# A change to a kernel

A Trainium2 kernel in raw Bass. Each change is traced through the code before it is run; then its result is given, and at the end why.

## The inputs

From the reference program:

~~~python
D_MODEL = 1024
BATCH = 1
SEQ = 128
DEPTH = 2
DEC_BATCH = 1
DEC_SEQ = 512
PAST_LEN = 128
GRID_W = 64
HEAD_DIM = 64
NA_HEADS = 4
NA_WIN_ROWS = 8
NA_WIN_COLS = 16
NA_QCOLS = 16
NA_KCOLS = 32
POOL_GROUPS = 4
POOL_GW = 64
POOL_WINDOWS = (2, 4, 8, 16)
MLA_HEADS = 4
MLA_Q_RANK = 256
MLA_KV_RANK = 128
MLA_NOPE = 64
MLA_ROPE = 32
MLA_V = 64
SWA_HEADS = 4
SWA_KV_HEADS = 2
SWA_WINDOW = 128
SWA_BLOCK = 128
D_FF = 4 * D_MODEL
Q_BLOCK = 128
ROPE_THETA = 10000.0
EPS = 1e-6
NEG = -1e30
IN_SIZES = (NA_HEADS * HEAD_DIM, NA_HEADS * HEAD_DIM, NA_HEADS * HEAD_DIM,
            POOL_GROUPS * POOL_GW,
            MLA_Q_RANK, MLA_KV_RANK, MLA_ROPE,
            SWA_HEADS * HEAD_DIM, SWA_KV_HEADS * HEAD_DIM, SWA_KV_HEADS * HEAD_DIM)
IN_COLS = sum(IN_SIZES)
MIX_WIDTH = NA_HEADS * HEAD_DIM + POOL_GROUPS * POOL_GW + MLA_HEADS * MLA_V + SWA_HEADS * HEAD_DIM
kernel_name = 'hybrid_dit_parallel_heads_step'
~~~

The reference program's inputs, by name, type and shape:

~~~text
x_prompt: float32 [1, 128, 1024]
x_sample: float32 [1, 512, 1024]
cache_na_k: float32 [1, 2, 128, 4, 64]
cache_na_v: float32 [1, 2, 128, 4, 64]
cache_mla_ckv: float32 [1, 2, 128, 128]
cache_mla_kpe: float32 [1, 2, 128, 32]
cache_swa_k: float32 [1, 2, 128, 2, 64]
cache_swa_v: float32 [1, 2, 128, 2, 64]
c: float32 [1, 1024]
c_ctx: float32 [1024]
norm1: float32 [2, 1024]
norm2: float32 [2, 1024]
w_ada: float32 [2, 1024, 6144]
b_ada: float32 [2, 6144]
w_in: float32 [2, 1024, 1952]
w_out: float32 [2, 1024, 1024]
na_q_norm: float32 [2, 64]
na_k_norm: float32 [2, 64]
na_rpb: float32 [2, 4, 15, 31]
pool_w: float32 [2, 4, 64, 64]
pool_scale: float32 [2, 256]
mla_q_a_norm: float32 [2, 256]
mla_w_uq: float32 [2, 256, 384]
mla_kv_norm: float32 [2, 128]
mla_w_ukv: float32 [2, 128, 512]
mla_q_norm: float32 [2, 96]
mla_k_norm: float32 [2, 96]
swa_q_norm: float32 [2, 64]
swa_k_norm: float32 [2, 64]
swa_sink: float32 [2, 4]
mlp_w1: float32 [2, 1024, 4096]
mlp_w2: float32 [2, 4096, 1024]
~~~

## The kernel

This version passes the check below. Parts that the changes do not touch are left out, as marked.

~~~python
from contextlib import ExitStack
import numpy as np
import concourse.bass as bass
from concourse import mybir
ALU = mybir.AluOpType
ACT = mybir.ActivationFunctionType
AX_X = mybir.AxisListType.X
F32 = mybir.dt.float32
F32R = mybir.dt.float32r
P = 128
D = 1024
KC = D // P
DEPTH = 2
CTX, LAT, PAST = 128, 512, 128
NTOK = CTX + LAT
NT = NTOK // P
HALF = NTOK // 2
GRID_W = 64
ROWS = LAT // GRID_W
# ... lines 20 to 28 left out
QK = NOPE + ROPE
SCALE = HD ** -0.5
SCALE_C = QK ** -0.5
COLS = {"naq": 0, "nak": 256, "nav": 512, "pool": 768, "cq": 1024, "ckv": 1280, "swq": 1440, "swkv": 1696}
KPE = 1408
UW = 256
WU = KC * UW
GROUPS = 8
# ... lines 37 to 48 stand in the diff
NCB, QC, KCOLS = 4, 16, 32
KEY_START = [min(max(min(max(QC * b - 8, 0), GRID_W - 16), 0), GRID_W - KCOLS) for b in range(NCB)]
# ... lines 51 to 93 left out
        self.at = {s[:-1]: i for i, s in enumerate(steps)}
# ... lines 95 to 106 left out
def hybrid_kernel(nc, a, o):
# ... lines 108 to 111 left out
    trans_ix, acc_ix = Index(trans), Index(acc)
    pairs = [(l, *p) for l in range(DEPTH) for kind in "CAD" for p in attention_pairs(kind)]
    pair_at = {p: i for i, p in enumerate(pairs)}
    def signals(i, h=1):
        before = sum(2 if p[1] == "C" else 1 for p in pairs[:i])
        return before + (h + 1 if pairs[i][1] == "C" else 1)
# ... lines 118 to 123 left out
    def at(name, off, shape, dt=F32):
# ... lines 125 to 143 left out
    ones = sb("ones", [P, P])
# ... lines 145 to 158 left out
    gcol, warm = few[:, 0:2], few[:, 2:3]
# ... lines 160 to 203 left out
    st = at("st", T1, [P, 2, NT, 256])
# ... lines 205 to 219 left out
    with ctx:
        ps = ctx.enter_context(nc.psum_tensor("ps", [P, 4096], F32))
# ... lines 222 to 240 left out
        t_done, p_done, m_done, y_done = sem("t_done"), sem("p_done"), sem("m_done"), sem("y_done")
# ... lines 242 to 244 left out
        w_hi_ready, p_read, t_act, m_act = sem("w_hi_ready"), sem("p_read"), sem("t_act"), sem("m_act")
        cond_exp, ada_rows, sq_ready, sqrt_ready = sem("cond_exp"), sem("ada_rows"), sem("sq_ready"), sem("sqrt_ready")
        h_hi_ready, st_sq, st_sqrt, t_hi = sem("h_hi_ready"), sem("st_sq"), sem("st_sqrt"), sem("t_hi")
        exp_done, pt_ready, mix_hi, mixp_hi, z_hi_ready, z_relu_ready = (
            sem("exp_done"), sem("pt_ready"), sem("mix_hi"), sem("mixp_hi"), sem("z_hi_ready"), sem("z_relu_ready"))
        dve_chain = sem("dve_chain")
        w_lo_ready, t_dve, m_dve, y_read = sem("w_lo_ready"), sem("t_dve"), sem("m_dve"), sem("y_read")
# ... lines 252 to 254 left out
        h_lo_ready, st_mean, st_normed = sem("h_lo_ready"), sem("st_mean"), sem("st_normed")
        kpe_copied = sem("kpe_copied")
        max_ready, p_normed, mix_lo, x_updated = sem("max_ready"), sem("p_normed"), sem("mix_lo"), sem("x_updated")
# ... lines 258 to 271 left out
        def acc_view(i):
            b = acc_banks(i)
            return ps[:, 512 * b:512 * b + 1024].rearrange("p (a n) -> p a n", a=2)[:, :, 0:HALF]
# ... lines 275 to 299 left out
        def norm_at(l, n):
            return l * len(NORMS) + NORMS.index(n)
# ... lines 302 to 326 left out
        def mixed(k, part):
            if k in (4, 5):
                return (mixc_hi, mixc_lo)[part][:, k - 4, :]
            return (h_hi, h_lo)[part][:, k, :]
        def mixed_at(l, pair):
            kind, b, hp = pair
# ... lines 333 to 335 left out
            if kind == "A":
                dst = [mixed(chunk, p)[:, CTX:NTOK].rearrange("p (r c) -> p r c", r=ROWS)[:, :, QC * b:QC * b + QC]
# ... lines 338 to 347 left out
        def probs(i, pair):
            kind, b, _ = pair
            return (pr_c if kind == "C" else pr_a)[:, i % 2, :, 0:keys_of(kind, b) * P]
        def probs_t(i, pair):
            kind, b, _ = pair
            return (pt_c if kind == "C" else pt_a)[:, i % 2, :, 0:keys_of(kind, b) * P]
        ada_slots = [x[:, i] for x, n in ((ada_own, OWN), (ada_mix, OVER_MIX), (ada_first, FIRST), (ada_room, ROOM))
# ... lines 355 to 362 stand in the diff
        ONE_BANK = [(("turn", k // 5), None) if k % 5 == 4 else (None, ("unit", k - k // 5)) for k in range(20)]
        def ada_banks(first):
            return (6, 6) if first % 48 == 32 else (4, 5)
        def ada_ticks_of(first):
            return ONE_BANK if first % 48 == 32 else TWO_BANKS
# ... lines 368 to 389 left out
        def _(sp):
            def row(ap, n):
                return ap.rearrange("(r c) -> r c", r=n)
            def load_weights(n):
                if n >= len(units):
                    return
                if n >= 2:
                    sp.wait_ge(w_lo_ready, n - 1)
                u = units[n]
                l, kind = u[0], u[1]
                dst = w_raw[:, n % 2, :]
                if kind == "up":
                    sp.dma_start(dst[:, 0:768].rearrange("p (k c) -> p k c", k=2),
                                 a["mla_w_uq"][l].rearrange("(k p) c -> p k c", p=P)).then_inc(w_dma[n % 2], 16)
                    sp.dma_start(dst[:, 768:1280], a["mla_w_ukv"][l]).then_inc(w_dma[n % 2], 16)
                    return
                if kind == "w2":
                    g, j = u[2], u[3]
                    src = a["mlp_w2"][l, 512 * g:512 * g + 512, 512 * j:512 * j + 512]
                    sp.dma_start(dst.rearrange("p (k c) -> p k c", k=GC),
                                 src.rearrange("(k p) c -> p k c", p=P)).then_inc(w_dma[n % 2], 16)
                    return
                if kind == "wo":
                    src = a["w_out"][l, :, UW * u[2]:UW * u[2] + UW]
                elif kind == "w1":
                    c = 512 * u[2] + UW * u[3]
                    src = a["mlp_w1"][l, :, c:c + UW]
                else:
                    src = a["w_in"][l, :, COLS[kind]:COLS[kind] + UW]
                sp.dma_start(dst.rearrange("p (k c) -> p k c", k=KC),
                             src.rearrange("(k p) c -> p k c", p=P)).then_inc(w_dma[n % 2], 16)
# ... lines 421 to 427 left out
            def load_adas(first, ks):
                for k in ks:
                    load_ada(first + k)
            sp.dma_start(x_in[:, 0, :], a["x_prompt"][0]).then_inc(x_in_dma, 16)
            sp.dma_start(x_in[:, 1:NT, :], a["x_sample"][0].rearrange("(t p) d -> p t d", p=P)).then_inc(x_in_dma, 16)
            for l in range(DEPTH):
# ... lines 434 to 447 stand in the diff
                    sp.wait_ge(st_normed, norm_at(l - 1, "swkv") + 1)
                    sp.wait_ge(t_done, trans_ix.at[(l - 1, "swk", 0)] + 1)
                    sp.wait_ge(p_normed, pair_at[(l - 1, "D", 3, 1)] + 1)
                    sp.wait_ge(m_done, acc_ix.at[(l - 1, "mix", 1)] + 1)
# ... lines 452 to 466 left out
                if l:
                    sp.wait_ge(m_done, acc_ix.at[(l - 1, "wo", KC - 1)] + 1)
# ... lines 469 to 473 left out
                sp.wait_ge(pv_done, pair_at[(l, "C", 3, 1)] + 1)
                sp.dma_start(a_vx[:, 1, :], a["cache_na_v"][0, l].rearrange("t h d -> t (h d)")).then_inc(ad_cache_dma, 16)
                sp.dma_start(d_v[:, NT, :], a["cache_swa_v"][0, l].rearrange("t h d -> t (h d)")).then_inc(ad_cache_dma, 16)
                sp.wait_ge(rpb_dma, 32 * DEPTH)
# ... lines 478 to 483 left out
                sp.wait_ge(p_read, proj_at[(l, "nav", NT - 1)] + 1)
                sp.dma_start(nav_rows[l].rearrange("(t p) d -> p t d", p=P), st[:, 0, 1:NT, :]).then_inc(nav_dma, 16)
                sp.dma_start(a_vx[:, 0, :], st[:, 0, 0, :]).then_inc(nav_dma, 16)
                sp.dma_start(o["na_v_new"][0, l].rearrange("t h d -> t (h d)"), st[:, 0, 0, :]).then_inc(out_st0, 16)
                sp.wait_ge(st_normed, norm_at(l, "nak") + 1)
                sp.dma_start(o["na_k_new"][0, l].rearrange("t h d -> t (h d)"), st[:, 1, 0, :]).then_inc(out_st1, 16)
# ... lines 490 to 494 left out
                load_weights(U + 10)
                load_adas(48 * l + 32, range(OWN))
                sp.wait_ge(st_normed, norm_at(l, "swkv") + 1)
                sp.dma_start(o["swa_k_new"][0, l].rearrange("t h d -> t (h d)"), st[:, 0, 0, 0:128]).then_inc(out_st0, 16)
                sp.dma_start(o["swa_v_new"][0, l].rearrange("t h d -> t (h d)"), st[:, 0, 0, 128:256]).then_inc(out_st0, 16)
                sp.dma_start(pool_rc[:, :], a["pool_rc"][1]).then_inc(rc_dma[1], 16)
                sp.wait_ge(m_done, acc_ix.at[(l, "pool", 1)] + 1)
                sp.dma_start(pool_rc0[:, :], a["pool_rc"][0]).then_inc(rc_dma[0], 16)
                load_adas(48 * l + 32, range(OWN, 16))
                for n in (11, 12, 13, 14):
                    load_weights(U + n)
                    if l + 1 < DEPTH:
                        if n == 12:
                            sp.wait_ge(pv_done, pair_at[(l, "D", 3, 1)] + 1)
                            load_adas(48 * (l + 1), range(6))
                        if n == 13:
                            load_adas(48 * (l + 1), range(6, ROOM))
                if l + 1 < DEPTH:
                    load_adas(48 * (l + 1), range(ROOM, 16))
                for n in range(15, 47):
                    load_weights(U + n)
            for t in range(NT):
                sp.wait_ge(t_act, trans_ix.last_reader(trans_ix.at[("out", t)])[1])
                dst = o["y_prompt"][0] if t == 0 else o["y_sample"][0, P * (t - 1):P * t]
                sp.dma_start(dst, y_out[:, t % 2, :]).then_inc(out_y[t % 2], 16)
            sp.wait_ge(out_y[0], 16 * 3)
            sp.wait_ge(out_y[1], 16 * 2)
            sp.wait_ge(out_ckv, 32 * DEPTH)
            sp.wait_ge(out_st0, 48 * DEPTH)
            sp.wait_ge(out_st1, 16 * DEPTH)
        @block.gpsimd
        def _(pool):
# ... lines 527 to 537 left out
            pool.wait_ge(rpb_dma, 16 * DEPTH)
            for l in range(DEPTH):
                pool.dma_start(rpb_pad[l], rpb_in[:, l, :]).then_inc(rpb_dma, 16)
            pool.wait_ge(rpb_dma, 32 * DEPTH)
# ... lines 542 to 555 left out
            for l in range(DEPTH):
# ... lines 557 to 572 left out
                pool.wait_ge(m_done, acc_ix.at[(l, "pool", 1)] + 1)
# ... lines 574 to 577 left out
        def _(act):
# ... lines 579 to 592 left out
            def ada_tick(first, k):
                unit = ada_ticks_of(first)[k][1]
# ... lines 595 to 600 left out
            def ada_ticks(first, ks):
                for k in ks:
                    ada_tick(first, k)
            def square_x(nrm, c):
                if c >= 2:
# ... lines 606 to 611 stand in the diff
            def h_halves(nrm, chunks=range(KC)):
# ... lines 613 to 626 left out
            def load_exp():
                do(nc.scalar.activation(warm[:, :], cexp[:, 0:1], ACT.Exp))
# ... lines 629 to 673 left out
            def attention(l, kind_list):
                todo = [(pair_at[(l, *p)], p) for kind in kind_list for p in attention_pairs(kind)]
                def exps(i, pair):
                    kind = pair[0]
                    act.wait_ge(max_ready, signals(i, 0))
# ... lines 679 to 683 left out
                    for h in range(2):
                        act.wait_ge(max_ready, signals(i, h))
# ... lines 686 to 689 left out
                def take_turned(i, pair):
# ... lines 691 to 693 left out
                    dst, n = probs_t(i, pair), keys_of(pair[0], pair[1])
                    w = min(n, 4) * P
                    src = ps[:, 2048:3072].rearrange("p (h n) -> p h n", h=2)[:, :, 0:w]
                    if n == 5:
                        copy(dst[:, :, 0:w], src)
                        copy(dst[:, :, w:w + P], ps[:, 3072:3072 + 2 * P].rearrange("p (h n) -> p h n", h=2), pt_ready)
                    else:
                        copy(dst[:, :, 0:w], src, pt_ready)
                def take_out(i, pair):
                    act.wait_ge(pv_done, i + 1)
# ... lines 704 to 710 stand in the diff
                    if 2 <= j < len(todo) + 2:
# ... lines 712 to 714 left out
                    if kind_list == "AD" and j < len(todo):
                        exps(*todo[j])
            for c in range(KC):
                act.wait_ge(t_done, c + 1)
                copy(xT[:, c, :], trans_view(c, NTOK), t_act)
            for l in range(DEPTH):
                act.wait_ge(t_done, KC + l + 1)
                copy(vcol[:, l, :], trans_view(KC + l, NVEC), t_act)
# ... lines 723 to 732 stand in the diff
                    for c in range(KC):
                        act.wait_ge(y_read, (l * GROUPS - 1) * KC + c + 1)
                        square_x(2 * l, c)
                    root_x(2 * l)
# ... lines 737 to 757 stand in the diff
                unit(2, "uq", lambda t: q_st[:, t, :], 4 * QK)
# ... lines 759 to 775 stand in the diff
                turn(l, "naq", 0)
                turn(l, "naq", 1)
                unit(5, "nav", lambda t: st[:, 0, t, :], 256, "nak")
# ... lines 779 to 793 left out
                for c in range(2):
                    i = acc_ix.at[(l, "pool", c)]
                    act.wait_ge(m_done, i + 1)
                    v = acc_view(i)
                    lat = PAD + CTX + 2 * PAD
                    copy(pool_in[:, c, PAD:PAD + CTX], v[:, 0, 0:CTX])
# ... lines 800 to 805 stand in the diff
                    copy(h_hi[:, 2 + c, :].rearrange("p (a n) -> p a n", a=2), acc_view(i), mixp_hi,
                         scale=vcol[:, l, R_PS + c:R_PS + c + 1])
                attention(l, "AD")
# ... lines 809 to 823 stand in the diff
                    split_hi(U + n + 1)
# ... lines 825 to 840 left out
            for t in range(NT):
                i = trans_ix.at[("out", t)]
                act.wait_ge(t_done, i + 1)
# ... lines 844 to 847 left out
        def _(dve):
# ... lines 849 to 852 left out
            def split_lo(n):
                if n >= len(units):
                    return
                dve.wait_ge(w_hi_ready, n + 1)
                w = unit_width(n)
                do(V.tensor_tensor(w_lo[:, n % 2, 0:w], w_raw[:, n % 2, 0:w], f32(w_hi[:, n % 2, 0:w]),
                                   ALU.subtract), w_lo_ready)
# ... lines 860 to 870 left out
            def ada_ticks(first, ks):
                for k in ks:
                    ada_tick(first, k)
            def add_square(nrm, c):
                if c:
                    dve.wait_ge(sq_ready, KC * nrm + c + 1)
                    do(V.tensor_tensor(rstd[:, :], sq[:, 0, :] if c == 1 else rstd[:, :], sq[:, c % 2, :], ALU.add), sum_used)
# ... lines 878 to 967 left out
            def attention(l, kind_list):
# ... lines 969 to 1004 left out
                def reciprocals(i, pair):
                    dve.wait_ge(exp_done, signals(i))
# ... lines 1007 to 1009 left out
                def take_out(i, pair):
                    dve.wait_ge(mix_hi, i + 1)
                    dst, src = mixed_at(l, pair)
                    do(V.tensor_tensor(dst[1], src, f32(dst[0]), ALU.subtract), mix_lo)
                for j in range(len(todo) + 4):
                    if j >= 4:
                        take_out(*todo[j - 4])
                    if kind_list == "C" and 1 <= j < len(todo) + 1:
                        reciprocals(*todo[j - 1])
                    if j < len(todo):
# ... lines 1020 to 1026 stand in the diff
                for m, dst, src in ((0, x[:, 0:CTX], v[:, 0, 0:CTX]), (1, x[:, CTX:HALF], v[:, 0, CTX:HALF]),
                                    (1, x[:, HALF:NTOK], v[:, 1, :])):
                    last = dst.shape[1] == HALF
                    do(V.scalar_tensor_tensor(dst, src, gate[:, m:m + 1], dst, ALU.mult, ALU.add),
                       sem if last else None)
# ... lines 1032 to 1036 left out
                               vcol[:, 0, R_C:NVEC].rearrange("p (m k) -> p m k", m=2),
                               cexp[:, :].rearrange("p (m k) -> p m k", m=2), ALU.mult), cond_ready)
# ... lines 1039 to 1047 stand in the diff
                if l:
                    mean(2 * l)
                late = 48 * l + 16
                ada_ticks(late, late_ticks(l, 0))
                h_of(2 * l)
                dve.wait_ge(gain_dma, 16 * len(GAINS) * (l + 1))
# ... lines 1054 to 1064 stand in the diff
                do(V.tensor_copy(k_st[:, NT, :, NOPE:QK],
# ... lines 1066 to 1074 stand in the diff
                norm(l, "naq")
                split_lo(U + 6)
                norm(l, "nak")
                split_lo(U + 7)
# ... lines 1079 to 1082 left out
                dve.wait_ge(m_act, acc_ix.last_reader(acc_ix.at[(l, "pool", 1)])[1])
# ... lines 1084 to 1093 left out
                attention(l, "AD")
                for j in range(4):
                    split_lo(U + 9 + j + 1)
                    for d in (2 * j, 2 * j + 1):
# ... lines 1098 to 1118 stand in the diff
                                               ALU.mult), z_sq_ready)
# ... lines 1120 to 1123 left out
                    else:
                        for d in range(4 * u[3], 4 * u[3] + 4):
                            dve.wait_ge(y_done, gg * KC + d + 1)
# ... lines 1127 to 1134 stand in the diff
            M = nc.tensor
            did = {"p": 0, "t": 0, "m": 0, "y": 0, "ada": 0, "pair": 0}
            def quiet():
                if did["p"]:
                    pe.wait_ge(p_read, did["p"])
                for n, ix, by_act, by_dve in (("t", trans_ix, t_act, t_dve), ("m", acc_ix, m_act, m_dve)):
                    for who, s in (("act", by_act), ("dve", by_dve)):
                        count = sum(x[-1] == who for x in ix.steps[:did[n]])
                        if count:
                            pe.wait_ge(s, count)
                if did["y"]:
                    pe.wait_ge(y_read, did["y"])
                if did["ada"]:
                    pe.wait_ge(ada_rows, did["ada"] // 4)
                if did["pair"]:
                    pe.wait_ge(pt_ready, did["pair"])
                    pe.wait_ge(mix_lo, did["pair"])
            def wait_read(ix, i, by_act, by_dve):
                who, count = ix.last_reader(i)
                pe.wait_ge(by_act if who == "act" else by_dve, count)
            def transpose_step(key, pieces):
                i = trans_ix.at[key]
                assert i == did["t"], (key, i, did)
                if i >= 2:
                    wait_read(trans_ix, i - 2, t_act, t_dve)
                v = trans_view(i, 1024)
                for src, c in pieces:
                    last = M.transpose(v[0:src.shape[1], c:c + src.shape[0]], src,
                                       ident[0:src.shape[0], 0:src.shape[0]])
                last.then_inc(t_done, 1)
                did["t"] += 1
            def begin_acc(key):
                i = acc_ix.at[key]
                assert i == did["m"], (key, i, did)
                before = [j for j in range(i) if acc_banks(j) == acc_banks(i)]
                if before:
                    wait_read(acc_ix, before[-1], m_act, m_dve)
                did["m"] += 1
                return acc_view(i)
            def three(out, w_pair, x_pair, first, last):
                w, wl = w_pair
                x, xl = x_pair
                for n, (lhs, rhs) in enumerate(((w, x), (w, xl), (wl, x))):
                    for a_ in range(2):
                        ins = M.matmul(out[:, a_, :], lhs, rhs[:, HALF * a_:HALF * a_ + HALF],
                                       start=first and n == 0, stop=last and n == 2)
                return ins
            def ada_tick(first, k):
                turned, unit = ada_ticks_of(first)[k]
                b_acc, b_turn = ada_banks(first)
                if turned:
# ... lines 1186 to 1189 left out
                    for j in range(4):
                        last = M.transpose(bank(b_turn)[:, P * j:P * j + P], ada_row[:, P * j:P * j + P], ident[:, :])
                    last.then_inc(ada_turned, 1)
                if unit:
# ... lines 1194 to 1200 left out
                    for j in range(AR):
                        last = M.matmul(ps[32 * j:32 * j + 32, c:c + AC], cond[:, AR * (u % 2) + j, :],
                                        ada_slots[ada_place(u)][:, j, :], start=u % 2 == 0, stop=u % 2 == 1,
                                        skip_group_check=True)
                    last.then_inc(ada_used, 1)
                    did["ada"] += 1
            def ada_ticks(first, ks):
                for k in ks:
                    ada_tick(first, k)
            def sums(l, which):
                nrm = 2 * l + (which == "sum2")
                out = begin_acc((l, which))
                pe.wait_ge(sum_used, (KC - 1) * (nrm + 1))
# ... lines 1214 to 1223 stand in the diff
                        pe.wait_ge(p_read, i - 1)
                    tok = slice(P * t, P * t + P)
                    if name == "uq":
                        w = [x[:, s, 0:768].rearrange("p (k c) -> p k c", k=2) for x in (w_hi, w_lo)]
                        x, cols, kk = (cqT_hi[:, :, tok], cqT_lo[:, :, tok]), 4 * QK, 2
                    elif name == "ukv":
                        w = [x[:, s, 768:1280].rearrange("p (k c) -> p k c", k=1) for x in (w_hi, w_lo)]
                        x = [y[:, tok].unsqueeze(1) for y in (ckvT_hi, ckvT_lo)]
                        cols, kk = 512, 1
                    else:
                        w = [x[:, s, :].rearrange("p (k c) -> p k c", k=KC) for x in (w_hi, w_lo)]
                        x, cols, kk = (h_hi[:, :, tok], h_lo[:, :, tok]), UW, KC
                    for k in range(kk):
                        if wait_h is not None and t == 0:
                            pe.wait_ge(h_lo_ready, wait_h + k + 1)
                        for q, (p, r) in enumerate(((0, 0), (1, 0), (0, 1))):
                            last = M.matmul(bank(i % 2)[:, 0:cols], x[p][:, k, :], w[r][:, k, :],
# ... lines 1241 to 1247 stand in the diff
                    if kind != "C" and i - 2 >= todo[0][0]:
                        pe.wait_ge(exp_done, signals(i - 2))
                    out = scores(i, pair)
                    for h in range(2):
                        if kind == "C" and i > todo[0][0]:
                            pe.wait_ge(exp_done, signals(i - 1, h))
# ... lines 1254 to 1272 left out
                        for n, (c, rhs) in enumerate(keys):
                            width = int(np.prod(rhs.shape[1:]))
                            dst = out[:, h, c:c + width]
                            if len(rhs.shape) == 3:
                                dst = dst.rearrange("p (r c) -> p r c", r=ROWS)
                            last = M.matmul(dst, lhs, rhs, start=True, stop=True, skip_group_check=True)
                        if h or kind == "C":
                            last.then_inc(scored, 1)
                def turn(i, pair):
                    pe.wait_ge(p_normed, i + 1)
                    if i > todo[0][0]:
                        pe.wait_ge(pt_ready, i)
                    for h in range(2):
                        for j in range(keys_of(pair[0], pair[1])):
                            c = 2048 + 512 * h + P * j if j < 4 else 3072 + P * h
                            last = M.transpose(ps[:, c:c + P], probs(i, pair)[:, h, P * j:P * j + P], ident[:, :])
                    last.then_inc(turned, 1)
                def values(i, pair):
                    kind, b, hp = pair
                    pe.wait_ge(pt_ready, i + 1)
                    if i > todo[0][0]:
                        pe.wait_ge(mix_lo, i)
                    n = keys_of(kind, b)
                    for j in range(n):
                        for h in range(2):
# ... lines 1298 to 1307 left out
                            last = M.matmul(ps[64 * h:64 * h + 64, 3584:3584 + P], v,
                                            probs_t(i, pair)[:, h, P * j:P * j + P], start=j == 0, stop=j == n - 1)
                    last.then_inc(pv_done, 1)
# ... lines 1311 to 1318 stand in the diff
                        values(*todo[j - 3])
                did["pair"] += len(todo)
# ... lines 1321 to 1324 left out
            pe.wait_ge(vec_dma, 16 * 6 * DEPTH)
# ... lines 1326 to 1334 stand in the diff
                if l:
                    sums(l, "sum1")
                    quiet()
# ... lines 1338 to 1348 stand in the diff
                               + [(cache_in[:, 0:P], NTOK)])
# ... lines 1350 to 1369 stand in the diff
                project(l, U + 5, "nav")
                pe.wait_ge(st_normed, norm_at(l, "nak") + 1)
                for hp in range(2):
                    transpose_step((l, "nak", hp), [(st[:, 1, t, P * hp:P * hp + P], P * t) for t in range(NT)]
# ... lines 1374 to 1383 stand in the diff
                    w = [x[:, (U + 8) % 2, :].rearrange("p (k c) -> p k c", k=KC)[:, :, P * c:P * c + P] for x in (w_hi, w_lo)]
# ... lines 1385 to 1390 stand in the diff
                pe.wait_ge(pool_w_dma, 64 * (l + 1))
                wait_read(trans_ix, trans_ix.at[(l, "swk", 0)], t_act, t_dve)
                ada_ticks(48 * l + 32, range(5))
                for c in range(2):
                    pe.wait_ge(pool_ready[c], l + 1)
                    out = begin_acc((l, "mix", c))
                    lat = PAD + CTX + 2 * PAD
                    cut = lat + HALF - CTX
                    M.matmul(out[:, 0, 0:CTX], pool_w[:, c, :], pool_in[:, c, PAD:PAD + CTX], start=True, stop=True)
# ... lines 1400 to 1427 stand in the diff
                    u = units[U + n]
# ... lines 1429 to 1432 left out
                    if u[1] == "w1":
                        w = [x[:, s, :].rearrange("p (k c) -> p k c", k=KC) for x in (w_hi, w_lo)]
                        for cc in range(2):
                            out = begin_acc((l, "z", g, 2 * j + cc))
                            c = P * cc
                            for k in range(KC):
                                if (g, j, cc) == (0, 0, 0):
                                    pe.wait_ge(h_lo_ready, (2 * l + 1) * KC + k + 1)
                                last = three(out, (w[0][:, k, c:c + P], w[1][:, k, c:c + P]),
                                             (h_hi[:, k, :], h_lo[:, k, :]), k == 0, k == KC - 1)
                            last.then_inc(m_done, 1)
                    else:
                        w = [x[:, s, :].rearrange("p (k c) -> p k c", k=GC) for x in (w_hi, w_lo)]
                        pe.wait_ge(z_lo_ready, (gg + 1) * GC)
                        for dd in range(4):
# ... lines 1448 to 1455 left out
                            for k in range(GC):
                                slot = GC * (g % 2) + k
                                last = three(out, (w[0][:, k, c:c + P], w[1][:, k, c:c + P]),
# ... lines 1459 to 1480 left out
    cols = np.zeros((P, 3, KCOLS), np.float32)
# ... lines 1482 to 1489 left out
        for n, at in ((CTX, PAD), (LAT, PAD + CTX + 2 * PAD)):
# ... lines 1491 to 1514 left out
~~~

## The check

Each version is built for the chip and then run in the instruction-level simulator with its race detector on. The run must end, and the outputs must be finite and agree with the reference within bounds. A version can fail by a data race, a semaphore race, a deadlock, NaN or inf, wrong values, a read of memory that it has not written, or a refusal by the build. The simulator fills memory that was never written with NaN and refuses most reads of bytes that still belong to an earlier tile.

## Change 1, to the kernel above

~~~diff
--- before.py
+++ after.py
@@ -37,12 +37,15 @@
 GC = D_FF // P // GROUPS
 AR, AC = 4, 256
 OWN, OVER_MIX, FIRST, ROOM = 2, 2, 6, 11
+AFTER_X = OWN + OVER_MIX + FIRST
 def ada_place(u):
     seq, k = u // 16 % 3, u % 16
     if u < FIRST:
         return OWN + OVER_MIX + u
     if seq == 0 and u >= 48 and k < ROOM:
         return OWN + OVER_MIX + FIRST + k
+    if AFTER_X <= u < AFTER_X + 5:
+        return OWN + OVER_MIX + FIRST + u - AFTER_X
     return u % OWN if seq == 2 or (seq == 0 and u >= 48) else u % (OWN + OVER_MIX)
 def ada_before(u):
     return [v for v in range(u) if ada_place(v) == ada_place(u)]
@@ -355,8 +358,10 @@
                      for i in range(n)]
         def wait_ada(eng, u):
             eng.wait_ge(ada_dma[ada_place(u)], 16 * (len(ada_before(u)) + 1))
+        def in_attention(l):
+            return 20 if l + 1 < DEPTH else 15
         def late_ticks(l, stage):
-            cuts = ((0, 0, 9, 14, 18), (0, 8, 12, 16, 18))[min(l, 1)]
+            cuts = ((0, 0, 4, 9, 14, 18), (0, 8, 8, 12, 15, 18))[min(l, 1)]
             return range(cuts[stage], cuts[stage + 1])
         TWO_BANKS = [(("turn", (k - 5) // 4) if k >= 5 and k % 4 == 1 else None, ("unit", k) if k < 16 else None)
                      for k in range(18)]
@@ -434,14 +439,15 @@
                 for r, src, n in ((R_ADA, a["b_ada"][l], 48), (R_N1, a["norm1"][l], 8), (R_N2, a["norm2"][l], 8),
                                   (R_PS, a["pool_scale"][l], 2), (R_C, a["c_ctx"], 8), (R_C + 8, a["c"][0], 8)):
                     sp.dma_start(vec_in[r:r + n, l, :], row(src, n)).then_inc(vec_dma, 16)
-            load_adas(0, range(FIRST + OWN + OVER_MIX))
+            load_adas(0, range(AFTER_X))
+            sp.wait_ge(t_done, KC)
+            load_adas(0, range(AFTER_X, 16))
+            load_weights(0)
             sp.dma_start(rope_d[:, :, :, :], a["rope_d"]).then_inc(const_dma, 16)
             sp.dma_start(rope_c[:, :, :, :], a["rope_c"]).then_inc(const_dma, 16)
             sp.dma_start(band[:, :, :], a["band"]).then_inc(const_dma, 16)
             sp.dma_start(col_mask[:, :, :], a["col_mask"]).then_inc(const_dma, 16)
-            load_weights(0)
             load_weights(1)
-            load_adas(0, range(FIRST + OWN + OVER_MIX, 16))
             for l in range(DEPTH):
                 U = 45 * l
                 if l:
@@ -606,6 +612,7 @@
                     act.wait_ge(sum_used, (KC - 1) * nrm + max(c - 2, 1))
                 do(nc.scalar.activation(sq[:, c % 2, :], xT[:, c, :], ACT.Square), sq_ready)
             def root_x(nrm):
+                do(nc.scalar.activation(warm[:, :], ones[:, 0:1], ACT.Sqrt))
                 l, name = nrm // 2, ("sum1", "sum2")[nrm % 2]
                 act.wait_ge(m_dve, acc_ix.last_reader(acc_ix.at[(l, name)])[1])
                 do(nc.scalar.activation(rstd[:, :], rstd[:, :], ACT.Sqrt), sqrt_ready)
@@ -704,7 +711,7 @@
                     dst, src = mixed_at(l, pair)
                     copy(dst[0], src, mix_hi)
                 for j in range(len(todo) + 3):
-                    if kind_list == "AD" and j < 15:
+                    if kind_list == "AD" and j + 5 < in_attention(l):
                         ada_tick(48 * l + 32, j + 5)
                     if kind_list == "C" and j < len(todo):
                         exps(*todo[j])
@@ -723,10 +730,10 @@
             do(nc.scalar.activation(cexp[:, :], vcol[:, 0, R_C:NVEC], ACT.Exp, scale=-1.0), cond_exp)
             for c in range(KC):
                 square_x(0, c)
-            ada_ticks(0, range(4))
+            ada_ticks(0, range(8))
             root_x(0)
             split_hi(0)
-            ada_ticks(0, range(4, 18))
+            ada_ticks(0, range(8, 18))
             for l in range(DEPTH):
                 U = 45 * l
                 if l:
@@ -737,21 +744,22 @@
                 late = 48 * l + 16
                 ada_ticks(late, late_ticks(l, 0))
                 h_halves(2 * l)
-                def unit(n, name, dst, cols, root_of=None, tiles=NT, split=True):
+                def unit(n, name, dst, cols, root_of=None, tiles=NT, split=True, first=0):
                     if split:
                         split_hi(U + n + 1)
-                    for t in range(tiles):
+                    for t in range(first, tiles):
                         evacuate(l, name, t, dst(t), cols)
                         if t == 1 and root_of:
                             root(l, root_of)
                 unit(0, "cq", lambda t: cq_st[:, t, :], 256)
                 square(l, "cq")
+                ada_ticks(late, late_ticks(l, 1))
                 unit(1, "ckv", lambda t: ckv_st[:, t, :], 160, "cq")
                 square(l, "ckv")
                 turn(l, "cq", 0)
                 turn(l, "cq", 1)
                 root(l, "ckv")
-                ada_ticks(late, late_ticks(l, 1))
+                ada_ticks(late, late_ticks(l, 2))
                 turn(l, "ckv", 0)
                 act.dma_start(o["mla_ckv_new"][0, l], ckv_st[:, 0, 0:KV_RANK]).then_inc(out_ckv, 16)
                 act.dma_start(o["mla_kpe_new"][0, l], ckv_st[:, 0, KV_RANK:KV_RANK + ROPE]).then_inc(out_ckv, 16)
@@ -759,17 +767,19 @@
                 square(l, "q")
                 unit(2, "ukv", lambda t: None, 0, "q", NT + 1, split=False)
                 square(l, "k")
-                ada_ticks(late, late_ticks(l, 2))
+                ada_ticks(late, late_ticks(l, 3))
                 act.wait_ge(gcol_dma, 32 * (l + 1))
                 for h in range(4):
                     turn(l, "q", h)
                 root(l, "k")
-                ada_ticks(late, late_ticks(l, 3))
+                ada_ticks(late, late_ticks(l, 4))
+                unit(3, "naq", lambda t: st[:, 0, t, :], 256, tiles=2, split=False)
                 load_exp()
                 for h in range(4):
                     turn(l, "k", h)
                 attention(l, "C")
-                unit(3, "naq", lambda t: st[:, 0, t, :], 256)
+                unit(3, "naq", lambda t: st[:, 0, t, :], 256, first=2, tiles=4, split=False)
+                unit(3, "naq", lambda t: st[:, 0, t, :], 256, first=4)
                 square(l, "naq")
                 unit(4, "nak", lambda t: st[:, 1, t, :], 256, "naq")
                 square(l, "nak")
@@ -800,6 +810,7 @@
                     copy(pool_in[:, c, lat:lat + HALF - CTX], v[:, 0, CTX:HALF])
                     copy(pool_in[:, c, lat + HALF - CTX:lat + LAT], v[:, 1, :], m_act)
                 ada_ticks(48 * l + 32, range(5))
+                load_exp()
                 for c in range(2):
                     i = acc_ix.at[(l, "mix", c)]
                     act.wait_ge(m_done, i + 1)
@@ -809,15 +820,15 @@
                 for j in range(5):
                     if j < 4:
                         split_hi(U + 9 + j + 1)
-                    if j:
-                        for c in (2 * j - 2, 2 * j - 1):
+                    for c in (2 * j - 1, 2 * j):
+                        if 0 <= c < KC:
                             act.wait_ge(m_dve, acc_ix.last_reader(acc_ix.at[(l, "wo", c)])[1])
                             square_x(2 * l + 1, c)
                 root_x(2 * l + 1)
                 more = l + 1 < DEPTH
-                ada_ticks(48 * (l + 1), range(8 * more))
+                ada_ticks(48 * l + 32, range(in_attention(l), 20))
+                ada_ticks(48 * (l + 1), range(12 * more))
                 h_halves(2 * l + 1, range(4))
-                ada_ticks(48 * (l + 1), range(8 * more, 12 * more))
                 h_halves(2 * l + 1, range(4, KC))
                 ada_ticks(48 * (l + 1), range(12 * more, 18 * more))
                 for n in range(13, 45):
@@ -1020,7 +1031,7 @@
                         maxima(*todo[j])
                     if kind_list == "AD" and 1 <= j < len(todo) + 1:
                         reciprocals(*todo[j - 1])
-                    if kind_list == "AD" and j < 15:
+                    if kind_list == "AD" and j + 5 < in_attention(l):
                         ada_tick(48 * l + 32, j + 5)
             def add_gated(d, gate, v, sem):
                 x = xT[:, d, :]
@@ -1039,9 +1050,10 @@
             do(V.memset(hstat[:, :], 1.0))
             for c in range(KC):
                 add_square(0, c)
+            ada_ticks(0, range(6))
             mean(0)
             split_lo(0)
-            ada_ticks(0, range(18))
+            ada_ticks(0, range(6, 18))
             dve.wait_ge(const_dma, 64)
             for l in range(DEPTH):
                 U = 45 * l
@@ -1054,11 +1066,12 @@
                 dve.wait_ge(cache_dma, 64 * (l + 1))
                 split_lo(U + 1)
                 split_lo(U + 2)
+                ada_ticks(late, late_ticks(l, 1))
                 norm(l, "cq")
                 turn(l, "cq", 0)
                 turn(l, "cq", 1)
                 norm(l, "ckv")
-                ada_ticks(late, late_ticks(l, 1))
+                ada_ticks(late, late_ticks(l, 2))
                 turn(l, "ckv", 0)
                 do(V.tensor_copy(k_st[:, 0:NT, :, NOPE:QK],
                                  ckv_st[:, :, KV_RANK:KV_RANK + ROPE].unsqueeze(2).broadcast_to([P, NT, 4, ROPE])))
@@ -1066,9 +1079,9 @@
                                  cache_in[:, 128:160].unsqueeze(1).broadcast_to([P, 4, ROPE])), kpe_copied)
                 split_lo(U + 3)
                 norm(l, "q")
-                ada_ticks(late, late_ticks(l, 2))
+                ada_ticks(late, late_ticks(l, 3))
                 norm(l, "k")
-                ada_ticks(late, late_ticks(l, 3))
+                ada_ticks(late, late_ticks(l, 4))
                 attention(l, "C")
                 split_lo(U + 4)
                 split_lo(U + 5)
@@ -1098,21 +1111,22 @@
                         i = acc_ix.at[(l, "wo", d)]
                         dve.wait_ge(m_done, i + 1)
                         add_gated(d, mod[:, l % 2, GATE1 + d, :], acc_view(i), m_dve)
-                        if d >= 2:
-                            add_square(2 * l + 1, d - 2)
-                for c in (KC - 2, KC - 1):
-                    add_square(2 * l + 1, c)
+                        if d:
+                            add_square(2 * l + 1, d - 1)
+                add_square(2 * l + 1, KC - 1)
                 mean(2 * l + 1)
                 more = l + 1 < DEPTH
+                ada_ticks(48 * l + 32, range(in_attention(l), 20))
                 h_of(2 * l + 1, {0: lambda: ada_ticks(48 * (l + 1), range(6 * more)),
-                                 4: lambda: ada_ticks(48 * (l + 1), range(6 * more, 14 * more))})
+                                 2: lambda: ada_ticks(48 * (l + 1), range(6 * more, 10 * more)),
+                                 5: lambda: ada_ticks(48 * (l + 1), range(10 * more, 14 * more))})
                 ada_ticks(48 * (l + 1), range(14 * more, 18 * more))
                 for n in range(13, 45):
-                    split_lo(U + n + 1)
                     u = units[U + n]
                     g = u[2]
                     gg = l * GROUPS + g
                     if u[1] == "w1":
+                        split_lo(U + n + 1)
                         for c in (2 * u[3], 2 * u[3] + 1):
                             dve.wait_ge(m_act, acc_ix.last_reader(acc_ix.at[(l, "z", g, c)])[1])
                             do(V.tensor_tensor(z_sq[:, c % 2, :], z_relu[:, c % 2, :], z_relu[:, c % 2, :],
@@ -1127,8 +1141,10 @@
                             b = 4 + 2 * (d % 2)
                             v = ps[:, 512 * b:512 * b + 1024].rearrange("p (a n) -> p a n", a=2)[:, :, 0:HALF]
                             add_gated(d, mod[:, l % 2, GATE2 + d, :], v, y_read)
+                            if d % 4 == 0:
+                                split_lo(U + n + 1)
                             if g == GROUPS - 1 and d >= KC // 2 and l + 1 < DEPTH:
-                                for c in (2 * d - KC, 2 * d - KC + 1):
+                                for c in {4: (1, 2), 5: (3, 4), 6: (5,), 7: (6, 7)}[d]:
                                     add_square(2 * (l + 1), c)
         @block.tensor
         def _(pe):
@@ -1214,10 +1230,10 @@
                 for a_ in range(2):
                     last = M.matmul(out[:, a_, :], ones[:, :], rstd[:, HALF * a_:HALF * a_ + HALF], start=True, stop=True)
                 last.then_inc(m_done, 1)
-            def project(l, n, name, tiles=NT, wait_h=None):
+            def project(l, n, name, tiles=range(NT), wait_h=None):
                 s = n % 2
                 pe.wait_ge(w_lo_ready, n + 1)
-                for t in range(tiles):
+                for t in tiles:
                     i = proj_at[(l, name, t)]
                     assert i == did["p"]
                     if i >= 2:
@@ -1241,7 +1257,7 @@
                                             start=k == 0 and q == 0, stop=k == kk - 1 and q == 2)
                     last.then_inc(p_done, 1)
                     did["p"] += 1
-            def attention(l, kind_list):
+            def attention(l, kind_list, before_turn):
                 todo = [(pair_at[(l, *p)], p) for kind in kind_list for p in attention_pairs(kind)]
                 def score(i, pair):
                     kind, b, hp = pair
@@ -1311,8 +1327,10 @@
                 for j in range(len(todo) + 3):
                     if j < len(todo):
                         score(*todo[j])
-                    if kind_list == "AD" and j < 15:
+                    if kind_list == "AD" and j + 5 < in_attention(l):
                         ada_tick(48 * l + 32, j + 5)
+                    if j in before_turn:
+                        before_turn[j]()
                     if 2 <= j < len(todo) + 2:
                         turn(*todo[j - 2])
                     if j >= 3:
@@ -1326,9 +1344,9 @@
             for l in range(DEPTH):
                 transpose_step(("vec", l), [(vec_in[0:NVEC, l, :], 0)])
             pe.wait_ge(cond_ready, 1)
-            ada_ticks(0, range(4))
+            ada_ticks(0, range(8))
             sums(0, "sum1")
-            ada_ticks(0, range(4, 18))
+            ada_ticks(0, range(8, 18))
             for l in range(DEPTH):
                 U = 45 * l
                 quiet()
@@ -1338,11 +1356,12 @@
                 late = 48 * l + 16
                 ada_ticks(late, late_ticks(l, 0))
                 project(l, U, "cq", wait_h=2 * l * KC)
+                ada_ticks(late, late_ticks(l, 1))
                 project(l, U + 1, "ckv")
                 pe.wait_ge(st_normed, norm_at(l, "cq") + 1)
                 for c in range(2):
                     transpose_step((l, "cq", c), [(cq_st[:, t, P * c:P * c + P], P * t) for t in range(NT)])
-                ada_ticks(late, late_ticks(l, 1))
+                ada_ticks(late, late_ticks(l, 2))
                 pe.wait_ge(st_normed, norm_at(l, "ckv") + 1)
                 pe.wait_ge(cache_dma, 64 * (l + 1))
                 transpose_step((l, "ckv", 0), [(ckv_st[:, t, 0:P], P * t) for t in range(NT)]
@@ -1350,20 +1369,25 @@
                 pe.wait_ge(t_dve, 3 * l + 2)
                 project(l, U + 2, "uq")
                 pe.wait_ge(t_dve, 3 * l + 3)
-                project(l, U + 2, "ukv", NT + 1)
-                ada_ticks(late, late_ticks(l, 2))
+                project(l, U + 2, "ukv", range(NT + 1))
+                ada_ticks(late, late_ticks(l, 3))
                 pe.wait_ge(st_normed, norm_at(l, "q") + 1)
                 for h in range(4):
                     transpose_step((l, "q", h), [(q_st[:, t, QK * h:QK * h + QK], P * t) for t in range(NT)])
-                ada_ticks(late, late_ticks(l, 3))
+                ada_ticks(late, late_ticks(l, 4))
+                project(l, U + 3, "naq", range(2))
                 pe.wait_ge(st_normed, norm_at(l, "k") + 1)
                 for h in range(4):
                     transpose_step((l, "k", h), [(k_st[:, t, h, :], P * t) for t in range(NT + 1)])
                 quiet()
-                attention(l, "C")
-                quiet()
-                project(l, U + 3, "naq")
+                def more_naq(t):
+                    pe.wait_ge(exp_done, signals(pair_at[(l, "C", 3, 1)], 0))
+                    project(l, U + 3, "naq", range(t, t + 1))
+                attention(l, "C", {10: lambda: more_naq(2), 11: lambda: more_naq(3)})
+                project(l, U + 3, "naq", range(4, NT))
                 project(l, U + 4, "nak")
+                pe.wait_ge(pt_ready, did["pair"])
+                pe.wait_ge(mix_lo, did["pair"])
                 pe.wait_ge(st_normed, norm_at(l, "naq") + 1)
                 for hp in range(2):
                     transpose_step((l, "naq", hp), [(st[:, 0, t, P * hp:P * hp + P], P * t) for t in range(NT)])
@@ -1374,10 +1398,7 @@
                                    + [(cache_in[:, 160 + P * hp:160 + P * hp + P], NTOK)])
                 project(l, U + 6, "swq")
                 project(l, U + 7, "swkv")
-                pe.wait_ge(st_normed, norm_at(l, "swq") + 1)
-                for hp in range(2):
-                    transpose_step((l, "swq", hp), [(st[:, 1, t, P * hp:P * hp + P], P * t) for t in range(NT)])
-                quiet()
+                pe.wait_ge(p_read, did["p"])
                 pe.wait_ge(w_lo_ready, U + 9)
                 for c in range(2):
                     out = begin_acc((l, "pool", c))
@@ -1385,6 +1406,10 @@
                     for k in range(KC):
                         last = three(out, (w[0][:, k, :], w[1][:, k, :]), (h_hi[:, k, :], h_lo[:, k, :]), k == 0, k == KC - 1)
                     last.then_inc(m_done, 1)
+                    if c == 0:
+                        pe.wait_ge(st_normed, norm_at(l, "swq") + 1)
+                        for hp in range(2):
+                            transpose_step((l, "swq", hp), [(st[:, 1, t, P * hp:P * hp + P], P * t) for t in range(NT)])
                 pe.wait_ge(st_normed, norm_at(l, "swkv") + 1)
                 transpose_step((l, "swk", 0), [(st[:, 0, t, 0:P], P * t) for t in range(NT)]
                                + [(cache_in[:, 416:544], NTOK)])
@@ -1400,28 +1425,37 @@
                     M.matmul(out[:, 0, CTX:HALF], pool_w[:, c, :], pool_in[:, c, lat:cut], start=True, stop=True)
                     M.matmul(out[:, 1, :], pool_w[:, c, :], pool_in[:, c, cut:lat + LAT], start=True, stop=True)\
                         .then_inc(m_done, 1)
-                quiet()
                 pe.wait_ge(pads_set, l + 1)
                 pe.wait_ge(av_dma, 16 * 2 * NCB * (l + 1))
                 pe.wait_ge(nav_dma, 32 * (l + 1))
                 pe.wait_ge(ad_cache_dma, 32 * (l + 1))
                 pe.wait_ge(dv_ready, l + 1)
-                attention(l, "AD")
-                quiet()
-                for j in range(4):
-                    n = U + 9 + j
+                wait_read(acc_ix, acc_ix.at[(l, "mix", 0)], m_act, m_dve)
+                def w_out(d, ks, order=(4, 5, 0, 1, 2, 3, 6, 7)):
+                    n = U + 9 + d // 2
                     pe.wait_ge(w_lo_ready, n + 1)
                     w = [x[:, n % 2, :].rearrange("p (k c) -> p k c", k=KC) for x in (w_hi, w_lo)]
-                    for d in (2 * j, 2 * j + 1):
-                        out = begin_acc((l, "wo", d))
-                        c = P * (d % 2)
-                        order = (4, 5, 0, 1, 2, 3, 6, 7)
-                        for k in order:
-                            last = three(out, (w[0][:, k, c:c + P], w[1][:, k, c:c + P]), (mixed(k, 0), mixed(k, 1)),
-                                         k == order[0], k == order[-1])
+                    out = begin_acc((l, "wo", d)) if ks[0] == 0 else acc_view(acc_ix.at[(l, "wo", d)])
+                    c = P * (d % 2)
+                    for q in ks:
+                        k = order[q]
+                        last = three(out, (w[0][:, k, c:c + P], w[1][:, k, c:c + P]), (mixed(k, 0), mixed(k, 1)),
+                                     q == 0, q == KC - 1)
+                    if ks[-1] == KC - 1:
                         last.then_inc(m_done, 1)
-                quiet()
+                def first_w_out():
+                    pe.wait_ge(mix_lo, pair_at[(l, "A", 3, 1)] + 1)
+                    pe.wait_ge(exp_done, signals(pair_at[(l, "D", 3, 0)]))
+                    w_out(0, range(6))
+                attention(l, "AD", {2: lambda: wait_read(acc_ix, acc_ix.at[(l, "mix", 1)], m_act, m_dve),
+                                    20: first_w_out})
+                pe.wait_ge(exp_done, signals(pair_at[(l, "D", 3, 1)]))
+                pe.wait_ge(mix_lo, did["pair"])
+                w_out(0, (6, 7))
+                for d in range(1, KC):
+                    w_out(d, range(KC))
                 sums(l, "sum2")
+                ada_ticks(48 * l + 32, range(in_attention(l), 20))
                 if l + 1 < DEPTH:
                     ada_ticks(48 * (l + 1), range(18))
                 for n in range(13, 45):
~~~

### Trace

1. The diff, hunk by hunk.
 - `ada_place`: units 10..14 go to places 10..14 instead of `u % 4`; `AFTER_X` = 10.
 - `in_attention(l)` = 20 for l=0, 15 for l=1; `late_ticks` gets five stages.
 - SP prologue: loads of units 10..15 wait `t_done >= KC`, then `load_weights(0)`.
 - ACT `root_x`: a dummy Sqrt from `ones` into `warm`.
 - ACT, DVE, PE attention: the ada tick bound becomes `j + 5 < in_attention(l)`.
 - First layer ticks: PE and ACT take 8 before the sum, DVE 6.
 - `unit` gains `first`; naq tiles 0,1 move before the k turns, 2 and 3 into attention "C".
 - ACT `load_exp` before the mix copies; `square_x` order 2j-1, 2j.
 - Ticks `range(in_attention(l), 20)` appear after the second norm's root, mean and sums.
 - DVE: `add_square` one step earlier; `split_lo` moved in the MLP; `h_of` callbacks at 0, 2, 5.
 - PE: several `quiet()` calls replaced by narrower waits; swq transposes between pool 0 and 1; `w_out(0, range(6))` inside attention "AD".

2. Prologue. Units 0..5 sit at places 4..9 and 6..9 at 2,3,0,1, so ten loads need no earlier reader. Unit 15 has place 15 % 4 = 3, after unit 7. Can the weights load behind it starve? PE runs ticks 0..7 before `sums(0, "sum1")`, with a turn at tick 5. ACT's ticks 0..7 cover the row copies, and DVE's ticks 0..5 cover the first turn. None of these needs weights 0, so SP gets past unit 15. Places 10..14 are free of earlier units; where `ada_room` lies is a line left out, though the `t_done` wait suits a region that held `x_in`.

3. Late ticks at l=0: stage 1 is ticks 0..3, with no turn. DVE sits in `split_lo(U + 2)`, waiting for ACT's `split_hi(U + 2)`, which follows ACT's stage 1. ACT needs only PE's units 16..19, issued after cq. No cycle appears in the printed lines; the SP loads for those units are left out.

4. naq during attention "C". `more_naq` waits `exp_done` at `signals(last C pair, 0)`, so head 0's reading is over before the projection banks (0 and 1) are written. Tile 2 needs tile 0 evacuated, which ACT does before attention. Tile 4 needs tile 2 evacuated, which ACT does after attention, and PE has by then issued all of attention's work. No hang there. Whether `st` at T1 overlays k_st or another live buffer is decided by lines left out.

5. Norm squares. With j=1, ACT takes c=1 and c=2; square 2 waits `sum_used` for the first add, which DVE issues at d=2 after `add_gated` 2. At j=4 only c=7 remains. At the end of the MLP, d=4 adds (1, 2), d=5 (3, 4), d=6 (5,), d=7 (6, 7); each square's `y_read` has been counted by then. Both close.

6. The removed `quiet()` before `sums(l, "sum2")`. `sum_used >= (KC - 1) * (nrm + 1)` is met only after DVE's last add, which follows the last `add_gated`, so every wo accumulator has been read. The wait closes that hazard.

7. `w_out(0, range(6))` leaves a group open through the last turns and values. These write banks 4, 5 and 7, and the wait on `(D, 3, 0)` frees a score buffer. The Trainium skill's PSUM page says a start clears bits only in the bank and quadrants it writes, so the open group survives if its banks are score banks. `acc_banks` is left out.

8. Ticks 15..19 at l=1: who supplies the weights for units 92..95? ONE_BANK gives units at every k with k % 5 != 4, as unit k - k // 5: ticks 0..3 are units 0..3, ticks 5..8 units 4..7, ticks 10..13 units 8..11, ticks 15..18 units 12..15. Base 48 + 32 = 80. With `in_attention(1)` = 15, attention runs j = 0..9, ticks 5..14, hence units 80 + 4 to 80 + 11. Units 92..95 are left for PE's `ada_ticks(48 * l + 32, range(in_attention(l), 20))`, placed after `sums(l, "sum2")`.

9. Slots for those units. For u = 80..95, `u // 16 % 3` = 2, so `ada_place` gives `u % OWN` = u % 2: two slots. Unit 92 shares slot 0 with 90 and 94; unit 93 shares slot 1 with 91 and 95. Loading 92 and 93 needs 90 and 91 used, at ticks 12 and 13, inside attention. Loading 94 needs 92 used, at tick 15. `load_ada`'s body is left out, but `ada_before` and `ada_used` exist for this reuse; overwriting 92 without that wait would be a race in its own right.

10. What stands behind that load on SP? The printed order at l=1 is `load_weights(U + 10)`, `load_adas(48 * l + 32, range(OWN))`, then `load_adas(48 * l + 32, range(OWN, 16))`, then `for n in (11, 12, 13, 14): load_weights(U + n)`. Waits on an engine's stream block what follows, so weights U+11 are not issued until unit 94's load gets past its wait.

11. What PE needs before tick 15. After attention it runs `w_out(d, range(KC))` for d = 1..7, with `n = U + 9 + d // 2` and `pe.wait_ge(w_lo_ready, n + 1)`. d=1 uses U+9; d=2,3 use U+10; d=4 uses U+11. `w_lo_ready >= U + 12` needs DVE `split_lo(U + 11)`, which needs ACT `split_hi(U + 11)`, which needs the DMA of U+11. Only SP issues it, in that loop.

12. The cycle: SP waits on `ada_used` of unit 92; PE issues unit 92 only after sum2; sum2 comes after w_out(4); w_out(4) waits on weights U+11; these sit behind SP's wait. ACT stops in `split_hi(U + 11)` and DVE in `split_lo(U + 11)`, so neither helps. In the version before, ticks to 19 ran in attention (j < 15), before any w_out. At l=0 that remains, since `in_attention(0)` = 20.

13. Weighing. The prologue, squares and narrower waits close on printed lines or rest on lines left out. The l=1 cycle holds on every schedule, because two slots, the SP order and the PE order are all printed. The forecast is a hang in layer 1's output projection.

Verdict before the run: it deadlocks (chance of passing: 5 in 100).

### Result

The version deadlocked.

~~~text
DeadlockException: Deadlock detected!
simulate(): machine quiescent with 8 timeline(s) still parked — deadlock:
  Core 0: DVE waits for ACT, ACT waits for SP, SP waits for PE, PE waits for DVE.
  Core 0: DVE is stuck at I-6414 (TensorTensor, kernel.py:869): w_hi_ready (Sem159) is 56 and must be >= 57. ACT I-3324 (Activation, kernel.py:588) would add 1, but comes 1 instruction after I-3323, where ACT is stuck; 33 more instructions would add to it.
  Core 0: ACT is stuck at I-3323 (EventSemaphore, just before kernel.py:588): w_dma0 (Sem106) is 464 and must be >= 480. SP I-548 (DMACopy, kernel.py:424) would add 16, but comes 2 instructions after I-544, where SP is stuck; 16 more instructions would add to it.
  Core 0: SP is stuck at I-544 (DMACopy, kernel.py:431): ada_used (Sem153) is 92 and must be >= 93. PE I-15755 (Matmult, kernel.py:1218) would add 1, but comes 203 instructions after I-15546, where PE is stuck; 3 more instructions would add to it.
  Core 0: PE is stuck at I-15546 (EventSemaphore, just before kernel.py:1195): w_lo_ready (Sem178) is 56 and must be >= 57. DVE I-6414 (TensorTensor, kernel.py:869) would add 1, but DVE is stuck at it; 33 more instructions would add to it.
  Core 0: PL is stuck at I-938 (TensorTensor, kernel.py:554): rstd_ready (Sem186) is 3 and must be >= 4. DVE I-6489 (Reciprocal, kernel.py:896) would add 1, but comes 46 instructions after I-6414, where DVE is stuck.
~~~

## Trying a fix

Steps 8 to 12 found it: SP stops at unit 94's load with `ada_used` 92, needing 93, while PE needs `w_lo_ready` 57, behind weights U+11 = 56. In layer 1, the loads of units 94 and 95 must follow the weights that `w_out` needs.

~~~diff
--- before.py
+++ after.py
@@ -507,5 +507,5 @@
                 sp.wait_ge(m_done, acc_ix.at[(l, "pool", 1)] + 1)
                 sp.dma_start(pool_rc0[:, :], a["pool_rc"][0]).then_inc(rc_dma[0], 16)
-                load_adas(48 * l + 32, range(OWN, 16))
+                load_adas(48 * l + 32, range(OWN, 16 if l + 1 < DEPTH else 14))
                 for n in (11, 12, 13, 14):
                     load_weights(U + n)
@@ -518,4 +518,6 @@
                 if l + 1 < DEPTH:
                     load_adas(48 * (l + 1), range(ROOM, 16))
+                else:
+                    load_adas(48 * l + 32, range(14, 16))
                 for n in range(15, 47):
                     load_weights(U + n)
~~~

Unit 93 waits only for unit 91, used at tick 13 inside attention, so weights U+11 to U+14 now come before the blocking loads. `w_out` and `sum2` can finish, PE uses units 92 and 93, and units 94 and 95 follow before U+15. Slot order and DMA counts stay the same. The remaining risk is bank 6 in layer 1's ticks outside attention, which the hang hid and which partly rests on left-out lines. Chance of passing: 85 in 100.

The patched version passed the check.

The run confirms that the patch cures the cycle and that nothing it hid fails the check; the patched version was not run on a chip. It gives up only the early place of two loads in layer 1. Weights U+14 need not precede them, so just after U+13 in the same loop would also serve. The forecast's "Unit 93 waits only for unit 91" rests on `load_ada`, whose body is left out; the message agrees with it, since SP stopped two instructions before weights U+11, at unit 94's load, and so had passed unit 93's with `ada_used` at 92.

## Why change 1 failed

An engine stops at its first unmet wait, so nothing that leads to the freeing of a slot may need work queued behind the load that waits for that slot. The rule comes from the code and the message. Before the change, `j < 15` ran ticks up to 19 inside attention, ahead of the whole output projection. A chip would hang too (not run), since the cycle lies in the kernel's own semaphore waits.

The trace in hindsight. The decision fell in steps 8 to 12, and the message bears out each link. Step 9 took the reuse wait from the left-out body of `load_ada`; the SP line of the message confirms it. Steps 3, 4 and 7 left open the loads of the late units, the overlay of `st` and the banks of the open group, and step 2 left open where `ada_room` lies. The patched version keeps those parts of the change and passes, so the check accepts them; a chip was not run.

To carry over. When work that frees a reused load slot moves later on one engine, check what the loading queue holds behind the load that waits for that slot, and whether the moved work now depends on it, for each layer separately.
